# A change to a kernel

A Trainium2 kernel in raw Bass. Each change is traced through the code before it is run; then its result is given, and at the end why.

## The inputs

From the reference program:

~~~python
D_MODEL = 1024
BATCH = 1
SEQ = 256
DEPTH = 2
N_MIXERS = 2
N_CONV = (DEPTH + 1) // 2
N_NSA = DEPTH // 2
CONV_WIDTH = 31
HEAD_DIM = 64
N_HEADS = D_MODEL // HEAD_DIM
N_KV = 4
GROUP = N_HEADS // N_KV
CMP_BLOCK = 32
CMP_STRIDE = 16
CMP_HIDDEN = 256
SLC_BLOCK = 64
N_SEL = 16
WINDOW = 512
Q_BLOCK = 32
ROPE_THETA = 10000.0
NSA_IN = N_HEADS * HEAD_DIM + 6 * N_KV * HEAD_DIM + 3 * N_HEADS
N_GROUPS = 4
EXPERTS_PER_GROUP = 8
N_EXPERTS = N_GROUPS * EXPERTS_PER_GROUP
EXPERT_TOPK = 2
D_EXPERT = 512
EXPERT_BLOCK = 256
PLE_DIM = 256
EPS = 1e-6
NEG = -1e30
kernel_name = "hybrid_conv_nsa_hmoe_ple"
_drawn_inputs = setup_inputs
def setup_inputs(seed: int = 0) -> dict:
    key = jax.random.key(seed)
    ks = iter(jax.random.split(key, 40))
    D, F = D_MODEL, D_EXPERT
    def nrm(shape, fan_in):
        return jax.random.normal(next(ks), shape, jnp.float32) * (fan_in ** -0.5)
    def gain(shape):
        return 1.0 + 0.02 * jax.random.normal(next(ks), shape, jnp.float32)
    def small(shape, s=0.02):
        return s * jax.random.normal(next(ks), shape, jnp.float32)
    x = jax.random.normal(next(ks), (BATCH, SEQ, D), jnp.float32)
    p = jax.random.normal(next(ks), (DEPTH, BATCH, SEQ, PLE_DIM), jnp.float32)
    offset = jax.random.randint(next(ks), (BATCH, 1), 0, 1024, dtype=jnp.int32)
    positions = (offset + jnp.arange(SEQ, dtype=jnp.int32)[None, :]).astype(jnp.int32)
    return {
        "x": x, "p": p, "positions": positions,
        "g_mix": gain((DEPTH, D)), "g_ffn": gain((DEPTH, D)), "g_ple": gain((DEPTH, D)),
        "conv_w_pw1": nrm((N_CONV, D, 2 * D), D), "conv_b_pw1": small((N_CONV, 2 * D)),
        "conv_w_dw": nrm((N_CONV, CONV_WIDTH, D), CONV_WIDTH), "conv_b_dw": small((N_CONV, D)),
        "conv_ln_g": gain((N_CONV, D)), "conv_ln_b": small((N_CONV, D)),
        "conv_w_pw2": nrm((N_CONV, D, D), D), "conv_b_pw2": small((N_CONV, D)),
        "nsa_w_in": nrm((N_NSA, D, NSA_IN), D),
        "nsa_q_norm": gain((N_NSA, HEAD_DIM)), "nsa_k_norm": gain((N_NSA, 3, HEAD_DIM)),
        "nsa_cmp_pe": small((N_NSA, 2, CMP_BLOCK, HEAD_DIM), 0.1),
        "nsa_cmp_w1": nrm((N_NSA, 2, CMP_BLOCK * HEAD_DIM, CMP_HIDDEN), CMP_BLOCK * HEAD_DIM),
        "nsa_cmp_w2": nrm((N_NSA, 2, CMP_HIDDEN, HEAD_DIM), CMP_HIDDEN),
        "nsa_w_out": nrm((N_NSA, N_HEADS * HEAD_DIM, D), N_HEADS * HEAD_DIM),
        "moe_w_rg": nrm((DEPTH, D, N_GROUPS), D), "moe_b_rg": small((DEPTH, N_GROUPS), 0.01),
        "moe_w_re": nrm((DEPTH, D, N_EXPERTS), D), "moe_b_re": small((DEPTH, N_EXPERTS), 0.01),
        "moe_w_gate": nrm((DEPTH, N_EXPERTS, D, F), D), "moe_w_up": nrm((DEPTH, N_EXPERTS, D, F), D),
        "moe_w_down": nrm((DEPTH, N_EXPERTS, F, D), F),
        "ple_w_proj": nrm((DEPTH, PLE_DIM, D), PLE_DIM), "ple_w_gate": nrm((DEPTH, D, D), D),
    }
def setup_inputs(seed=0):
    import zlib
    import numpy as np
    out = dict(_drawn_inputs(seed))
    spreads = {}
    factors = {'g_ple': 8.0, 'nsa_q_norm': 8.0, 'nsa_k_norm': 8.0, 'moe_b_rg': 2.769, 'moe_b_re': 4.107}
    for name, (base, spread) in spreads.items():
        noise = np.random.default_rng([zlib.crc32(name.encode()), seed]).standard_normal(out[name].shape)
        drawn = base * np.exp(spread * noise) if base else spread * noise
        out[name] = __import__('jax').numpy.asarray(drawn.astype(out[name].dtype))
    for name, factor in factors.items():
        out[name] = (out[name] * factor).astype(out[name].dtype)
    return out
~~~

## The kernel

This version passes the check below. Parts that the changes do not touch are left out, as marked.

~~~python
from contextlib import ExitStack
import numpy as np
import concourse.bass as bass
from concourse import mybir
ALU = mybir.AluOpType
ACT = mybir.ActivationFunctionType
F32 = mybir.dt.float32
I32 = mybir.dt.int32
AX = mybir.AxisListType
P = 128
DEPTH = 2
D = 1024
T = 256
NT = T // P
KD = D // P
TAPS = 31
HEADS, DH, NKV = 16, 64, 4
CMP_STRIDE, CMP_BLOCK, CMP_HID = 16, 32, 256
NC_ = T // CMP_STRIDE - 1
NG, NE, NEG_E = 4, 32, 8
# ... lines 21 to 39 left out
ROW_MIX, ROW_FFN, ROW_PLE, ROW_BPW1, ROW_BDW, ROW_LNG, ROW_LNB, NROWS = 0, 16, 32, 48, 64, 72, 80, 88
def build(nc, x, p, positions, g_mix, g_ffn, g_ple, conv_w_pw1, conv_b_pw1, conv_w_dw, conv_b_dw,
# ... lines 42 to 44 left out
    with ExitStack() as ctx:
        def sb(name, shape, dt=F32):
            return ctx.enter_context(nc.sbuf_tensor(name, shape, dt))
        def sem(name):
            return ctx.enter_context(nc.semaphore(name))
        PS = ctx.enter_context(nc.psum_tensor("PS", [P, 8, 512], F32))
        ring = sb("ring", [P, 2, 12288])
        wb = sb("wb", [P, 3, 4096])
        h = sb("h", [P, NT, D])
        hn = sb("hn", [P, NT, D])
        xnT = sb("xnT", [P, KD, T])
        ppw = sb("ppw", [P, 4096])
        ident = sb("ident", [P, P])
        ones = sb("ones", [P, P])
        upper = sb("upper", [P, P])
        cmask = sb("cmask", [P, 2, P])
        vecT = sb("vecT", [P, NROWS])
        g8 = sb("g8", [P, 2, 8])
        wr = sb("wr", [P, DEPTH, KD, NG + NE])
        rowb = sb("rowb", [1, DEPTH * (NG + NE)])
        rstd = sb("rstd", [P, 2, NT])
        iot = sb("iot", [P, 32])
        ioti = sb("ioti", [P, 32], I32)
        nhalf = sb("nhalf", [P, 1])
        colp = sb("colp", [P, 1])
        xtot = sb("xtot", [P, 1])
        tab = sb("tab", [P, 2, NE], I32)
        A = sb("arena", [P, 4480])
# ... lines 73 to 110 left out
        cg = rt(8).rearrange("p (t e) -> p t e", t=2)
        og = rt(8).rearrange("p (t e) -> p t e", t=2)
        lm = rt(64).rearrange("p (t e) -> p t e", t=2)
# ... lines 114 to 129 left out
        kcB = carve(128).rearrange("p (g u n) -> p g u n", g=NKV, u=2)
# ... lines 131 to 138 left out
        mka = carve(2 * NC_).rearrange("p (t n) -> p t n", t=2)
        mk1 = carve(2 * NC_).rearrange("p (t n) -> p t n", t=2)
# ... lines 141 to 151 left out
        prow = carve(512)
        mu, var = prow[:, 0:256], prow[:, 256:512]
        wdw = carve(8 * TAPS).rearrange("p (c w) -> p c w", c=8)
        accb = [carve(256) for _ in range(2)]
        dgb = carve(2 * PE_TAPS * P).rearrange("p (b i q) -> p b i q", b=2, i=PE_TAPS)
        pac = [ppw[:, 2304:2560], ppw[:, 2560:2816]]
        ptm = ppw[:, 2816:3072]
# ... lines 159 to 164 stand in the diff
        pT2 = eqr
        def w_gu(s):
            return ring[:, s, 0:8192].rearrange("p (g k f) -> p g k f", g=2, k=8)
        def w_dn(s):
            return ring[:, s, 8192:12288].rearrange("p (f c d) -> p f c d", f=2, c=2)
        def dense(buf):
            return buf.rearrange("p (k n) -> p k n", k=KD)
        WB = [wb[:, i, :] for i in range(3)]
        R0 = [ring[:, 0, 4096 * i:4096 * (i + 1)] for i in range(3)]
        R1 = [ring[:, 1, 4096 * i:4096 * (i + 1)] for i in range(3)]
        PW1 = [WB[0], WB[1], WB[2], R1[0]]
        PW2 = [R1[1], R1[2]]
        w_last = WB[1].rearrange("p (k f) -> p k f", k=8)
        cv0 = ppw[:, 0:KD * (T + TAPS - 1)].rearrange("p (k q) -> p k q", k=KD)
        cT = hn[:, :, :].rearrange("p t (k q) -> p (t k) q", q=T)
        S = ring[:, 1, :]
# ... lines 181 to 187 left out
        OT = S[:, 0:2048].rearrange("p (k q) -> p k q", k=8)
# ... lines 189 to 192 left out
        qT = hn[:, :, :].rearrange("p t (k q) -> p (t k) q", q=T)
        kT = xnT[:, :, :].rearrange("p (s g) q -> p s g q", s=2)
        x_in, vec_in, misc_in, p_in = sem("x_in"), sem("vec_in"), sem("misc_in"), sem("p_in")
# ... lines 196 to 203 left out
        in_in = [sem(f"in_in{i}") for i in range(5)]
# ... lines 205 to 209 left out
        const_ok = sem("const_ok")
# ... lines 211 to 214 left out
        pw1_mm, sig_ok, glu_ok, conv_ok, lnmm, ln_c, ln_sq, ln_r, silu_ok, out_mm = [
            sem(s) for s in ("pw1_mm", "sig_ok", "glu_ok", "conv_ok", "lnmm", "ln_c", "ln_sq",
                             "ln_r", "silu_ok", "out_mm")]
# ... lines 218 to 241 left out
        s_mm, s_max, s_exp, s_fac, s_scl, t_mm, pt_dve, pt_act, o_mm, o_ok = [
            sem(s) for s in ("s_mm", "s_max", "s_exp", "s_fac", "s_scl", "t_mm", "pt_dve", "pt_act", "o_mm",
                             "o_ok")]
        block = ctx.enter_context(nc.Block())
        @block.sync
        def _(sp):
# ... lines 248 to 259 left out
            def experts(L):
                with sp.Fori(1, NE // 2 - L) as it:
                    for s in range(2):
                        sp.wait_ge(slot_free, it * 2 + (s - 1 + NE * L))
                        expert(L, it * 2 + s, s)
                if L == 1:
                    sp.wait_ge(slot_free, NE + NE - 3)
                    expert(1, NE - 2, 0)
                    sp.wait_ge(slot_free, NE + NE - 2)
                    gate_up_load(1, NE - 1, R1[1], 1, gu_in[1])
                    down_load(1, NE - 1, R1[2], dn_in[1])
            def embeddings(L):
                sp.dma_start(pin, p[L, 0].rearrange("(t q) d -> q t d", q=P)).then_inc(p_in, 16)
# ... lines 273 to 285 stand in the diff
                    o = P * (c0 % 4)
                    sp.dma_start(dense(PW1[2 * (c0 // 4) + g])[:, :, o:o + P * (c1 - c0)], w).then_inc(pw1_in[i], 16)
# ... lines 288 to 293 stand in the diff
            sp.wait_ge(pw1_mm, 8)
            sp.dma_start(dense(WB[2]), cols(nsa_w_in[0], 2)).then_inc(in_in[2], 16)
            gate_up_load(0, 1, R1[0], 0, gu_in[1])
            sp.wait_ge(conv_ok, KD)
            embeddings(0)
            sp.wait_ge(out_mm, 4)
            gate_up_load(0, 1, R1[1], 1, gu_in[1])
            down_load(0, 1, R1[2], dn_in[1])
            experts(0)
            sp.wait_ge(slot_free, NE - 1)
            for n, b in ((3, 0), (4, 1), (0, 2)):
                sp.dma_start(dense(R0[b]), cols(nsa_w_in[0], n)).then_inc(in_in[n], 16)
            sp.wait_ge(slot_free, NE)
            sp.wait_ge(wT_ok, NE + 1)
# ... lines 308 to 314 left out
            sp.dma_start(dense(WB[0]), cols(nsa_w_in[0], 1)).then_inc(in_in[1], 16)
            sp.wait_ge(pl_mm, 4)
            sp.dma_start(WB[1].rearrange("p (j n) -> p j n", j=16),
# ... lines 318 to 321 left out
            sp.dma_start(WB[2].rearrange("p (j n) -> p j n", j=16),
                         nsa_cmp_w1[0, 1].rearrange("(j p) n -> p j n", p=P)).then_inc(w2_in[1], 16)
            sp.wait_ge(q_mm, 4)
            sp.dma_start(dense(WB[0]), cols(nsa_w_out[0], 0)).then_inc(in_in[0], 16)
            sp.wait_ge(c1_mm, 1)
            sp.dma_start(dense(WB[1]), cols(nsa_w_out[0], 1)).then_inc(in_in[1], 16)
            expert(1, 0, 0)
            sp.wait_ge(c1_mm, 2)
            sp.dma_start(dense(WB[2]), cols(ple_w_gate[1], 0)).then_inc(ple_in[0], 16)
            down_load(1, 1, R1[2], dn_in[1])
            sp.wait_ge(o_mm, 8)
            embeddings(1)
            sp.wait_ge(out_mm, 8)
            gate_up_load(1, 1, R1[0], 0, gu_in[1])
            gate_up_load(1, 1, R1[1], 1, gu_in[1])
            sp.dma_start(dense(WB[0]), cols(ple_w_gate[1], 1)).then_inc(ple_in[1], 16)
            gate_up_load(1, NE - 1, WB[1], 0, last_in)
            experts(1)
            for t in range(NT):
                sp.wait_ge(h_dve, H_DVE[6] - 2 + 2 * t)
                sp.dma_start(out[0, t * P:(t + 1) * P, :], h[:, t, :]).then_inc(out_st, 16)
            sp.wait_ge(out_st, 16 * NT)
        PLE_W = [[WB[0], WB[1]], [WB[2], WB[0]]]
        @block.tensor
        def _(pe):
            def norm_T(a, t):
                pe.wait_ge(hn_act if t else hn_dve, a + 1)
                for k in range(KD):
                    i = pe.transpose(PS[:, 4 + 2 * t + k // 4, (k % 4) * P:(k % 4 + 1) * P],
                                     hn[:, t, k * P:(k + 1) * P], ident[:, :])
# ... lines 352 to 355 left out
            def tokens_out(w, bank, t, done, a=None, lhs=xnT, start=True):
                for k in range(KD):
                    if a is not None:
                        xnT_ready(a, k, t)
                    i = pe.matmul(PS[:, bank, :], lhs[:, k, t * P:(t + 1) * P], w[:, k, :],
                                  start=start and k == 0, stop=(k == KD - 1))
                i.then_inc(done, 1)
            def embeddings_T(L):
                pe.wait_ge(p_in, 16 * (L + 1))
                for c in range(2):
                    for t in range(NT):
                        i = pe.transpose(PS[:, 4, (2 * c + t) * P:(2 * c + t + 1) * P], pin[:, t, c * P:(c + 1) * P], ident[:, :])
                i.then_inc(ptr, 1)
# ... lines 369 to 377 left out
            pe.wait_ge(const_ok, 1)
            pe.wait_ge(vec_in, 16 * N_VEC)
            pe.transpose(PS[:, 0, 0:NROWS], prow[0:NROWS, 0:P], ident[0:NROWS, 0:NROWS]).then_inc(vtr, 1)
            for c in range(2):
                i = pe.transpose(PS[:, 1, c * 8:c * 8 + 8], prow[0:8, P + c:P + 256:2], ident[0:8, 0:8])
            i.then_inc(vtr, 1)
            for c in range(KD):
                i = pe.transpose(PS[:, 2, c * TAPS:(c + 1) * TAPS], wdw_rows[:, c * P:(c + 1) * P],
                                 ident[0:TAPS, 0:TAPS])
# ... lines 387 to 389 left out
            def taps(c):
# ... lines 391 to 394 left out
                for i_ in range(PE_TAPS):
                    w = TAPS - PE_TAPS + i_
                    i = pe.matmul(PS[:, 4 + c % 2, 0:T], dgb[:, c % 2, i_, :], cv0[:, c, w:w + T],
                                  start=(i_ == 0), stop=(i_ == PE_TAPS - 1))
                i.then_inc(tap_mm, 1)
            def channel_sum(c):
                pe.wait_ge(conv_ok, c + 1)
                i = pe.matmul(PS[:, 6, 0:T], ones[:, :], cT[:, c, :], start=(c == 0), stop=(c == KD - 1))
                if c == KD - 1:
                    i.then_inc(lnmm, 1)
            for c in range(KD):
# ... lines 406 to 411 left out
                for g in range(2):
                    w = dense(PW1[2 * (c // 4) + g])
                    for k in range(KD):
                        xnT_ready(0, k, 1)
                        i = pe.matmul(PS[:, c % 4, g * T:(g + 1) * T], w[:, k, (c % 4) * P:(c % 4 + 1) * P],
# ... lines 417 to 423 left out
            for n in range(2):
                for t in range(NT):
                    pe.matmul(PS[:, 2 * n + t, :], ones[0:1, :], bpw2[:, 512 * n:512 * (n + 1)], start=True, stop=False)
            for c in range(KD - 3, KD):
                channel_sum(c)
            for c in range(KD):
                pe.wait_ge(ln_sq, c + 1)
                i = pe.matmul(PS[:, 7, 0:T], ones[:, :], xnT[:, c, :], start=(c == 0), stop=(c == KD - 1))
            i.then_inc(lnmm, 1)
            for n in range(2):
                pe.wait_ge(w2_in[n], 16)
                for t in range(NT):
                    if (n, t) == (1, 1):
                        embeddings_T(0)
                    for k in range(KD):
                        pe.wait_ge(silu_ok, k + 1)
                        i = pe.matmul(PS[:, 2 * n + t, :], cT[:, k, t * P:(t + 1) * P], dense(PW2[n])[:, k, :],
                                      start=False, stop=(k == KD - 1))
                    i.then_inc(out_mm, 1)
            embedding_product(0, 0, 0)
            embedding_product(0, 0, 1)
            def gather(lhs):
                for t in range(NT):
                    for j in range(4):
                        i = pe.matmul(PS[32 * j:32 * j + 32, BGX, 0:Q4], lhs[:, t, :], hn[:, t, Q4 * j:Q4 * (j + 1)],
# ... lines 449 to 480 left out
            def moe(L):
# ... lines 482 to 484 left out
                pe.wait_ge(misc_in, 16 * N_MISC)
# ... lines 486 to 586 left out
            for t in range(NT):
                for s in range(2):
                    pe.wait_ge(in_in[3 + s], 16)
# ... lines 590 to 599 left out
            pe.wait_ge(in_in[2], 16)
# ... lines 601 to 605 left out
            def q_products(t):
                for n in range(2):
                    pe.wait_ge(in_in[n], 16)
# ... lines 609 to 613 left out
            for s in range(2):
                for g in range(NKV):
                    i = pe.transpose(PS[:, s, g * P:(g + 1) * P], xp[:, s, g, :, :].rearrange("p u e -> p (u e)"), ident[:, :])
                i.then_inc(xpt_mm, 1)
            for s in range(2):
                i = pe.transpose(PS[:, 7, 16 * s:16 * s + 16], pei[0:16, s, :], ident[0:16, 0:16])
            i.then_inc(xpt_mm, 1)
            q_products(1)
            for s in range(2):
                pe.wait_ge(w2_in[s], 32)
                pe.wait_ge(B_ok, s + 1)
                w1 = (WB[1] if s == 0 else WB[2]).rearrange("p (j n) -> p j n", j=16)
# ... lines 626 to 628 left out
            def mlp_out(s):
# ... lines 630 to 632 left out
                for c in range(2):
                    i = pe.transpose(PS[:, 0, 256 + 64 * c:256 + 64 * c + 60], h1v[s][0:60, c * P:(c + 1) * P], ident[0:60, 0:60])
# ... lines 635 to 639 left out
                else:
                    for c in range(2):
                        for g in range(4):
                            for q in range(4):
                                i = pe.matmul(PS[32 * q:32 * q + NC_, 1, 256 + 64 * g:256 + 64 * g + 64], h1T[:, c, NC_ * g:NC_ * (g + 1)],
                                              w2c[:, 1, c, :], start=(c == 0 and g == 0), stop=(c == 1), skip_group_check=True)
                i.then_inc(kc_mm, 1)
            def k_T(b):
                for kk in range(2):
                    for t in range(NT):
                        m = 4 * (b // 2) + 2 * (b % 2) + kk
                        i = pe.transpose(PS[:, 6 + b % 2, (2 * kk + t) * P:(2 * kk + t + 1) * P], rotk[:, t, m, :, :], ident[:, :])
# ... lines 652 to 657 left out
            for b in range(4):
                for kk in range(2):
                    for t in range(NT):
                        hp = 2 * b + kk
                        i = pe.transpose(PS[:, 2 + b, (2 * kk + t) * P:(2 * kk + t + 1) * P],
                                         rotq[:, t, 2 * hp:2 * hp + 2, :], ident[:, :])
# ... lines 664 to 669 left out
            pe.transpose(PS[:, 0, 384:444], kcx[0:60, 2:4, :], ident[0:60, 0:60]).then_inc(kct_mm, 1)
            def scores(hp):
                g = hp // 2
                if hp > 0:
                    pe.wait_ge(s_max, 9 * hp - 1)
# ... lines 675 to 680 left out
            def probs_T(hp):
# ... lines 682 to 686 left out
                for n in range(12):
                    i_, s, q = n // 6, (n // 3) % 2, n % 3
                    src = Pb[:, hp % 2, i_, 128 * s:128 * s + 128] if q == 0 else \
                        Pb[:, hp % 2, i_, 256 + 256 * s + 128 * (q - 1):256 + 256 * s + 128 * q]
                    i = pe.transpose(PS[:, 4 + n // 4, (n % 4) * P:(n % 4 + 1) * P], src, ident[:, :])
                    if n % 4 == 3:
                        i.then_inc(t_mm, 1)
            def pv(hp):
# ... lines 695 to 697 left out
                if hp > 0:
                    pe.wait_ge(o_ok, hp)
# ... lines 700 to 706 left out
                for i_ in range(2):
                    hd = 2 * hp + i_
                    r = slice(32 * (hd % 4), 32 * (hd % 4) + NC_)
                    i = pe.matmul(PS[64 * i_:64 * i_ + 64, 7, 0:256], vcr[r, g, :], PcT[r, hd // 4, :],
                                  start=False, stop=True, skip_group_check=True)
                i.then_inc(o_mm, 1)
# ... lines 713 to 722 left out
            pe.wait_ge(sc_p, 1)
            for t in range(NT):
                for c in range(4):
                    i = pe.transpose(PS[:, 4 + c // 2, (2 * (c % 2) + t) * P:(2 * (c % 2) + t + 1) * P], Pc[:, t, 4 * c:4 * c + 4, :], ident[:, :])
            i.then_inc(sct_mm, 1)
            pe.wait_ge(pct_ok, 2)
# ... lines 729 to 743 stand in the diff
        @block.gpsimd
        def _(pool):
            g = nc.gpsimd
            own = [0]
            def link(i):
                own[0] += 1
                i.then_inc(c_pool, 1)
                pool.wait_ge(c_pool, own[0])
            link(g.memset(ident[:, :], 0.0))
            link(g.affine_select(out=ident[:, :], in_=ident[:, :], compare_op=ALU.not_equal, fill=1.0, base=0,
# ... lines 754 to 765 left out
            g.tensor_copy(colp[:, :], ioti[:, 0:1]).then_inc(const_ok, 1)
            def rsqrt(n, x):
                pool.wait_ge(var_ok, n)
                g.tensor_tensor(x, x, nhalf[0:x.shape[0], 0:1].broadcast_to(list(x.shape)), ALU.pow).then_inc(rs_ok, 1)
            def build_block(c32, cc, to_sel, to_wT, count, base, s_ok, w_ok, rows=None):
# ... lines 771 to 776 left out
                if rows is not None:
                    pool.wait_ge(row_dve, rows)
                    pool.wait_ge(row_act, rows)
# ... lines 780 to 820 left out
            for c in range(KD):
# ... lines 822 to 824 left out
                for i_ in range(POOL_TAPS):
                    w = TAPS - PE_TAPS - POOL_TAPS + i_
                    u = cv0[:, c, w:w + T]
# ... lines 828 to 847 left out
            for t in range(NT):
                for m, f in ((mka, NEG), (mk1, 0.0)):
                    link(g.affine_select(out=m[:, t, :], in_=m[:, t, :], compare_op=ALU.is_ge, fill=f,
                                         base=t * P - (CMP_BLOCK - 1), pattern=[[-CMP_STRIDE, NC_]], channel_multiplier=1))
# ... lines 852 to 864 left out
        def _(act):
            own = [0]
            def link(i):
                own[0] += 1
                i.then_inc(c_act, 1)
                act.wait_ge(c_act, own[0])
# ... lines 871 to 885 left out
                i.then_inc(xt_act, 1)
            def norm(a, row, then=None):
                norm_half(a)
                if then is not None:
                    then()
                if a == 0:
# ... lines 892 to 909 stand in the diff
                if c >= 2:
                    act.wait_ge(glu_ok, c - 1)
                nc.scalar.activation(sgm[c % 2], PS[:, c % 4, T:2 * T], ACT.Sigmoid,
                                     bias=vecT[:, ROW_BPW1 + 8 + c:ROW_BPW1 + 9 + c]).then_inc(sig_ok, 1)
                if c >= 2:
                    act.wait_ge(tap_mm, c - 1)
                for i_ in range(PE_TAPS):
# ... lines 917 to 927 stand in the diff
                                     bias=vecT[:, ROW_LNB + c:ROW_LNB + c + 1]).then_inc(silu_ok, 1)
            def moe(L):
                a = 3 * L + 1
                act.wait_ge(ptr, L + 1)
                nc.scalar.copy(pT2, PS[:, 4, :].rearrange("p (c q) -> p c q", c=2)).then_inc(pT_ok, 1)
                def products(n):
                    for t in range(NT):
                        act.wait_ge(pp_mm, 4 * L + 2 * n + t + 1)
                        nc.scalar.copy(pp[:, t, 512 * n:512 * (n + 1)], PS[:, 2 * n + t, :]).then_inc(pp_ok, 1)
                norm(a, ROW_FFN + 8 * L, lambda: products(0))
# ... lines 938 to 943 left out
                nc.scalar.copy(wrow, PS[:, 7, :].rearrange("p (a q) -> p a q", a=2)).then_inc(row_act, 1)
                g0 = (NE + 1) * L
                act.wait_ge(ga_mm, g0 + 1)
                nc.scalar.copy(xg, PS[:, BGX, 0:Q4]).then_inc(xg_ok, 1)
                with act.Fori(0, NE // 2) as it:
                    for s in range(2):
# ... lines 950 to 952 left out
                        nc.scalar.activation(gs[64:128, :], PS[0:64, BGU, 0:256], ACT.Silu).then_inc(sil_ok, 1)
                        act.wait_ge(ga_mm, gi)
                        nc.scalar.copy(xg, PS[:, BGX, 0:Q4]).then_inc(xg_ok, 1)
                        act.wait_ge(y_mm, n)
                        nc.scalar.copy(ysb, PS[:, BY, 0:Q4]).then_inc(y_ok, 1)
# ... lines 958 to 961 left out
                        with act.If(more > 0):
                            with act.Fori(0, more) as r:
                                c = before + r + 1
                                act.wait_ge(X["x_ga"], c)
                                nc.scalar.copy(xg, PS[:, BGX, 0:Q4]).then_inc(X["x_xg"], 1)
                                act.wait_ge(X["x_gu"], c)
                                nc.scalar.activation(gs[64:128, :], PS[0:64, BGU, 0:256], ACT.Silu).then_inc(X["x_sil"], 1)
                                act.wait_ge(X["x_y"], c)
                                nc.scalar.copy(ysb, PS[:, BY, 0:Q4]).then_inc(X["x_ysb"], 1)
                act.wait_ge(slot_free, NE * (L + 1))
                for j in (1, 3):
                    nc.scalar.copy(h[:, :, Q4 * j:Q4 * (j + 1)],
                                   PS[:, ACC + j, :].rearrange("p (t q) -> p t q", t=2)).then_inc(h_act, 1)
                norm(a + 1, ROW_PLE + 8 * L)
# ... lines 976 to 980 left out
                for t in range(NT):
                    for n in range(2):
                        act.wait_ge(pl_mm, 4 * L + 2 * t + n + 1)
                        nc.scalar.activation(hn[:, t, 512 * n:512 * (n + 1)], PS[:, 2 * n + t, :], ACT.Sigmoid).then_inc(pl_sig, 1)
                        if (t, n) == (1, 0) and L == 0:
                            xnT_copy(3, ROW_MIX + 8, 0)
            moe(0)
            norm_half(3)
            for t in range(NT):
                for s in range(2):
                    act.wait_ge(kv_dve, 2 * t + s + 1)
                    nc.scalar.copy(vv[:, t, s, :], PS[:, 2 + 2 * s + t, 256:512]).then_inc(kv_act, 1)
                    if (t, s) == (0, 0):
                        xnT_copy(3, ROW_MIX + 8, 1)
            act.wait_ge(gate_mm, 1)
            nc.scalar.activation(gt, PS[:, 6, 0:128].rearrange("p (t c) -> p t c", t=2)[:, :, 0:48], ACT.Sigmoid).then_inc(gate_ok, 1)
            for u in range(2):
                act.wait_ge(xp_mm, u + 1)
                nc.scalar.copy(xp[:, :, :, u, :], PS[:, u, :].rearrange("p (s g e) -> p s g e", s=2, g=4)).then_inc(xp_ok, 1)
            def squares_and_root(i, t, lo, n):
# ... lines 1001 to 1004 left out
                nc.scalar.activation(ssn[:, 24:24 + n], ssn[:, 24:24 + n], ACT.Sqrt).then_inc(root_ok, 1)
            for t in range(NT):
                squares_and_root(t, t, 16, 8)
            for t in range(NT):
                for n in range(2):
                    act.wait_ge(q_mm, 2 * t + n + 1)
                    nc.scalar.copy(raw[:, t, 8 * n:8 * n + 8, :],
# ... lines 1012 to 1018 left out
            def h1T_copy(s):
                act.wait_ge(c1_t, s + 1)
                nc.scalar.copy(h1T[:, :, 0:60], PS[:, 0, 256:384].rearrange("p (c n) -> p c n", c=2)[:, :, 0:60]).then_inc(c1_T, 1)
            def kT_copy(b, n):
                act.wait_ge(qt_mm, n)
                nc.scalar.copy(kT[:, b // 2, 2 * (b % 2):2 * (b % 2) + 2, :],
# ... lines 1025 to 1030 left out
            for b in range(4):
                act.wait_ge(qt_mm, 3 + b)
                nc.scalar.copy(qT[:, 2 * b:2 * b + 2, :], PS[:, 2 + b, :].rearrange("p (k q) -> p k q", k=2)).then_inc(qt_act, 1)
# ... lines 1034 to 1037 left out
            act.wait_ge(const_ok, 1)
            for q in range(4):
                i = nc.scalar.copy(vcr[32 * q:32 * q + NC_, :, :], PS[32 * q:32 * q + NC_, 1, 256:512].rearrange("p (g e) -> p g e", g=4))
            i.then_inc(vcr_ok, 1)
            def exps(hp):
                act.wait_ge(s_max, 8 * (hp + 1) + (hp + 1))
# ... lines 1044 to 1054 left out
            nc.scalar.activation(Pc[:, :, :, 0:NC_], Pc[:, :, :, 0:NC_], ACT.Exp, scale=SCALE).then_inc(sc_e, 1)
            act.wait_ge(sct_mm, 1)
            nc.scalar.copy(PcT[:, 0:2, :], PS[:, 4, :].rearrange("p (k q) -> p k q", k=2)).then_inc(pct_ok, 1)
            for hp in range(8):
                if hp >= 2:
                    act.wait_ge(o_mm, hp - 1)
                for b in (1, 2):
                    act.wait_ge(t_mm, 3 * hp + b + 1)
                    nc.scalar.copy(pT[:, hp % 2, 512 * b:512 * (b + 1)], PS[:, 4 + b, :]).then_inc(pt_act, 1)
                if hp < 7:
                    exps(hp + 1)
                act.wait_ge(o_mm, hp + 1)
                nc.scalar.copy(OT[:, hp, :], PS[:, 7, 0:256]).then_inc(o_ok, 1)
            moe(1)
        @block.vector
        def _(dve):
            v = nc.vector
            own = [0]
            def link(i):
                own[0] += 1
                i.then_inc(c_dve, 1)
                dve.wait_ge(c_dve, own[0])
            def bc(ap, dims):
                return ap.broadcast_to(dims)
# ... lines 1079 to 1090 left out
            def xnT_copy(a, row, t):
                dve.wait_ge(tr_ok, 4 * a + 2 * t + 1)
                v.tensor_tensor(xnT[:, 0:4, t * P:(t + 1) * P], PS[:, 4 + 2 * t, :].rearrange("p (k q) -> p k q", k=4),
                                bc(vecT[:, row:row + 4].unsqueeze(2), [P, 4, P]), ALU.mult).then_inc(xt_dve, 1)
# ... lines 1095 to 1113 left out
            norm(0, ROW_MIX)
            def glu(c):
                dve.wait_ge(sig_ok, c + 1)
                v.scalar_tensor_tensor(out=cv0[:, c, TAPS - 1:], in0=PS[:, c % 4, 0:T],
                                       scalar=vecT[:, ROW_BPW1 + c:ROW_BPW1 + c + 1], in1=sgm[c % 2],
                                       op0=ALU.add, op1=ALU.mult).then_inc(glu_ok, 1)
            glu(0)
            for c in range(KD):
# ... lines 1122 to 1125 left out
                for w in range(nv):
                    o = cT[:, c, :] if w % 2 == 0 else accb[0]
                    u = cv0[:, c, w:w + T]
                    if w == 0:
                        i = v.tensor_scalar(o, u, wdw[:, c, w:w + 1], vecT[:, ROW_BDW + c:ROW_BDW + c + 1], ALU.mult, ALU.add)
# ... lines 1131 to 1143 left out
                link(v.tensor_tensor(accb[1], PS[:, 4 + c % 2, 0:T], pac[c % 2], ALU.add))
# ... lines 1145 to 1148 left out
            link(v.tensor_scalar(mu, PS[:, 6, 0:T], 1.0 / D, None, ALU.mult))
# ... lines 1150 to 1152 left out
            v.tensor_scalar(var, PS[:, 7, 0:T], 1.0 / D, EPS, ALU.mult, ALU.add).then_inc(root_in, 1)
# ... lines 1154 to 1158 left out
            for n in range(2):
                for t in range(NT):
                    dve.wait_ge(out_mm, 2 * n + t + 1)
                    hs = h[:, t, 512 * n:512 * (n + 1)]
                    v.tensor_tensor(hs, PS[:, 2 * n + t, :], hs, ALU.add).then_inc(h_dve, 1)
            def first_of(vals, mx_, onehot, idx, n, d):
                link(v.tensor_reduce(mx_, vals, AX.X, ALU.max))
                link(v.tensor_tensor(d, vals, bc(mx_.unsqueeze(2), [P, 2, n]), ALU.subtract))
                link(v.tensor_scalar(onehot, d, 0.0, -BIGI, ALU.is_equal, ALU.mult))
                link(v.tensor_tensor(onehot, onehot, bc(iot[:, 0:n].unsqueeze(1), [P, 2, n]), ALU.add))
                link(v.tensor_reduce(idx, onehot, AX.X, ALU.min))
                link(v.tensor_tensor(onehot, onehot, bc(idx.unsqueeze(2), [P, 2, n]), ALU.is_equal))
            def xgT_copy(dst, L):
                gain = g8[:, :, 4 * L:4 * L + 4].rearrange("p c j -> p j c").unsqueeze(3)
                return v.tensor_tensor(dst.rearrange("p (j c) s -> p j c s", c=2),
                                       PS[:, BGX, Q4:Q4 + 256].rearrange("p (c j s) -> p j c s", c=2, j=4),
                                       bc(gain, [P, 4, 2, SLOTS]), ALU.mult)
# ... lines 1176 to 1179 left out
            def moe(L):
                a = 3 * L + 1
                norm(a, ROW_FFN + 8 * L)
                dve.wait_ge(rt_mm, L + 1)
                link(v.tensor_copy(R, PS[:, BGU, 0:128].rearrange("p (t e) -> p t e", t=2)[:, :, 0:36]))
                lg, le = R[:, :, 0:NG], R[:, :, NG:]
                link(v.tensor_reduce(sm[:, 0, :], lg, AX.X, ALU.max))
                v.tensor_tensor(dg, lg, bc(sm[:, 0, :].unsqueeze(2), [P, 2, NG]), ALU.subtract).then_inc(rt_d, 1)
                dve.wait_ge(rt_d, 2 * L + 1)
                link(v.tensor_scalar(og, dg, 0.0, -BIGI, ALU.is_equal, ALU.mult))
                link(v.tensor_tensor(og, og, bc(iot[:, 0:NG].unsqueeze(1), [P, 2, NG]), ALU.add))
                link(v.tensor_reduce(sm[:, 1, :], og, AX.X, ALU.min))
# ... lines 1192 to 1202 stand in the diff
                v.tensor_tensor(Cc, O1, O2, ALU.add).then_inc(rt_c, 1)
                v.tensor_tensor(sm[:, 3, :], sm[:, 6, :], sm[:, 2, :], ALU.subtract).then_inc(rt_d, 1)
                dve.wait_ge(rt_e, 2 * L + 2)
                link(v.tensor_reduce(sm[:, 8, :], eg, AX.X, ALU.add))
                link(v.tensor_scalar(sm[:, 9, :], sm[:, 4, :], 1.0, None, ALU.add))
                link(v.tensor_tensor(sm[:, 8, :], sm[:, 8, :], sm[:, 9, :], ALU.mult))
# ... lines 1209 to 1221 left out
                for m in range(2, T // SLOTS):
# ... lines 1223 to 1268 left out
                norm(a + 1, ROW_PLE + 8 * L)
# ... lines 1270 to 1272 left out
                for t in range(NT):
                    for n in range(2):
# ... lines 1275 to 1286 left out
                        if (t, n) == (1, 0) and L == 0:
                            xnT_copy(3, ROW_MIX + 8, 0)
# ... lines 1289 to 1293 left out
            def trig_args():
                dve.wait_ge(misc_in, 16 * N_MISC)
                dve.wait_ge(att_in, 16 * N_ATT)
                link(v.tensor_copy(posf[:, 0:2], posi[:, 0:2]))
                link(v.tensor_copy(posf[0:60, 2:3], posi[0:60, 2:3]))
                tc2, kc2 = tcc[0:60, 0:64].rearrange("p (f e) -> p f e", f=2), tcc[0:60, 64:128].rearrange("p (f e) -> p f e", f=2)
                for rows, dst, k, pos in ((P, trig[:, 0], trk[:, 0], posf[:, 0:1]), (P, trig[:, 1], trk[:, 1], posf[:, 1:2]),
                                          (60, tc2, kc2, posf[0:60, 2:3])):
                    v.tensor_scalar(dst, bc(invb[0:rows, :].unsqueeze(1), [rows, 2, DH // 2]), pos, None, ALU.mult).then_inc(c_dve, 1)
                    own[0] += 1
                dve.wait_ge(c_dve, own[0])
                for dst, k in ((trig, trk), (tcc[0:60, 0:64], tcc[0:60, 64:128])):
                    four = len(dst.shape) == 4
                    cos_d, cos_k = (dst[:, :, 0, :], k[:, :, 0, :]) if four else (dst[:, 0:32], k[:, 0:32])
                    link(v.tensor_scalar(k, dst, float(1 / (2 * np.pi)), None, ALU.mult))
                    link(v.tensor_scalar(cos_k, cos_k, 0.25, None, ALU.add))
                    reduce_angles(dst, k)
                    link(v.tensor_scalar(cos_d, cos_d, float(np.pi / 2), None, ALU.add))
                    v.tensor_scalar(dst, dst, PI_LO, -PI_LO, ALU.min, ALU.max).then_inc(trig_ok, 1)
            def gain_tables(dst, tr, gains, n):
# ... lines 1314 to 1316 left out
                for f, lo, gl in ((0, 0, 0), (0, 32, 32), (1, 32, 0)):
                    v.tensor_tensor(dst(f, lo), tr(f), g(gl), ALU.mult).then_inc(c_dve, 1)
                    own[0] += 1
                v.scalar_tensor_tensor(out=dst(1, 0), in0=tr(1), scalar=-1.0, in1=g(32), op0=ALU.mult, op1=ALU.mult).then_inc(c_dve, 1)
# ... lines 1321 to 1350 left out
            for i_, (t, lo, n) in enumerate(((0, 16, 8), (1, 16, 8), (0, 0, 16), (1, 0, 16))):
# ... lines 1352 to 1361 left out
                for m, lo2, nn in (((0, 0, 16),) if lo == 0 else ((1, 16, 4), (2, 20, 4))):
                    x_ = raw[:, t, lo2:lo2 + nn, :]
                    tA = bc(tcos[:, t, 0, m, :].unsqueeze(1), [P, nn, 64])
                    dst = rotq[:, t, :, :] if m == 0 else rotk[:, t, 4 * (m - 1):4 * m, 0, :]
                    tmp = rot_tmp[:, 0:64 * nn].rearrange("p (m e) -> p m e", m=nn)
                    v.tensor_tensor(dst, x_, tA, ALU.mult).then_inc(c_dve, 1)
# ... lines 1368 to 1409 left out
            for u in range(2):
                r = slice(64 * u, 64 * u + 64)
                v.tensor_copy(kcB[r, :, u, 0:NC_], PS[r, 0, 384:444].rearrange("p (g n) -> p g n", g=NKV)).then_inc(kcT_ok, 1)
            def maxes(hp):
# ... lines 1414 to 1416 left out
                for i_ in range(2):
                    for t in range(NT):
                        for s in range(2):
# ... lines 1420 to 1422 left out
                            v.tensor_tensor_reduce(Pb[:, hp % 2, i_, 256 * t + w * s:256 * t + w * (s + 1)],
                                                   PS[:, 2 * t + i_, w * s:w * (s + 1)], mk, 1.0, NEG, ALU.add, ALU.max,
                                                   mx[:, hp % 2, n:n + 1]).then_inc(s_max, 1)
                dve.wait_ge(s_max, 9 * hp + 8)
                v.tensor_scalar(nmx[:, hp % 2, :], mx[:, hp % 2, :], -SCALE, None, ALU.mult).then_inc(s_max, 1)
# ... lines 1428 to 1456 left out
            v.tensor_tensor(pc3, pc3, bc(cst[:, 0, :].unsqueeze(2), [P, 32, NC_]), ALU.subtract).then_inc(sc_d, 1)
# ... lines 1458 to 1465 left out
            v.tensor_tensor(Pc[:, :, :, 0:NC_], Pc[:, :, :, 0:NC_], bc(mk1.unsqueeze(2), [P, 2, 16, NC_]), ALU.mult).then_inc(sc_p, 1)
            dve.wait_ge(sct_mm, 1)
            v.tensor_copy(PcT[:, 2:4, :], PS[:, 5, :].rearrange("p (k q) -> p k q", k=2)).then_inc(pct_ok, 1)
            for hp in range(8):
# ... lines 1470 to 1472 left out
                if hp >= 2:
                    dve.wait_ge(o_mm, hp - 1)
# ... lines 1475 to 1477 left out
            for n in range(2):
                for t in range(NT):
                    dve.wait_ge(out_mm, 4 + 2 * n + t + 1)
# ... lines 1481 to 1503 left out
~~~

## The check

Each version is built for the chip and then run in the instruction-level simulator with its race detector on. The run must end, and the outputs must be finite and agree with the reference within bounds. A version can fail by a data race, a semaphore race, a deadlock, NaN or inf, wrong values, a read of memory that it has not written, or a refusal by the build. The simulator fills memory that was never written with NaN and refuses most reads of bytes that still belong to an earlier tile. The race detector takes semaphore waits and drains, with what follows from them, as order. Queue order serves between TensorE's matmuls and transposes, except in the row-tile case below; on another engine it does not order a compute instruction's write after an earlier compute instruction's read, whatever the distance. It also counts as data races, when nothing orders them, two engines on one PSUM bank and 32-partition quadrant, reads included; two matmuls from different row tiles of one tiling mode into one bank and quadrant; and two Pool instructions in which different Q7 cores both read or both write the same 16 partitions, the cores being counted from each operand's start partition. A wait on an engine's compute instruction covers its earlier compute instructions. Most reads of SBUF or PSUM bytes last written under another tensor's name are refused, padding included.

## Change 1, to the kernel above

~~~diff
--- before.py
+++ after.py
@@ -159,6 +159,7 @@
         bpw2 = carve(1024)[0:1, :]
         wdw_rows = ppw[0:TAPS, 3072:4096]
         posi = sb("posi", [P, 4], I32)
+        warm = sb("warm", [P, 1])
         pp = ppw[:, 0:2048].rearrange("p (t d) -> p t d", t=NT)
         wproj = ppw[:, 2048:4096].rearrange("p (c d) -> p c d", c=2)
         pin = ppw[:, 0:512].rearrange("p (t d) -> p t d", t=NT)
@@ -273,13 +274,6 @@
                 sp.dma_start(wproj, ple_w_proj[L].rearrange("(c p) d -> p c d", p=P)).then_inc(proj_in, 16)
             for t in range(NT):
                 sp.dma_start(h[:, t, :], x[0, t * P:(t + 1) * P, :]).then_inc(x_in, 16)
-            for r, v in ((ROW_MIX, g_mix), (ROW_FFN, g_ffn), (ROW_PLE, g_ple), (ROW_BPW1, conv_b_pw1),
-                         (ROW_BDW, conv_b_dw), (ROW_LNG, conv_ln_g), (ROW_LNB, conv_ln_b)):
-                rows = v.shape[0] * v.shape[1] // P
-                sp.dma_start(prow[r:r + rows, 0:P], v.rearrange("l (r c) -> (l r) c", c=P)).then_inc(vec_in, 16)
-            sp.dma_start(prow[0:8, P:P + 256], g_ffn.rearrange("l (r c) -> (l r) c", c=256)).then_inc(vec_in, 16)
-            sp.dma_start(wdw_rows, conv_w_dw[0]).then_inc(vec_in, 16)
-            sp.dma_start(bpw2, conv_b_pw2).then_inc(vec_in, 16)
             for i, (c0, c1) in enumerate(PW1_PARTS):
                 for g in range(2):
                     w = conv_w_pw1[0].rearrange("(k p) n -> p k n", p=P)[:, :, D * g + P * c0:D * g + P * c1]
@@ -288,6 +282,18 @@
             for n in range(2):
                 sp.dma_start(dense(PW2[n]), cols(conv_w_pw2[0], n)).then_inc(w2_in[n], 16)
             expert(0, 0, 0)
+            def small(dst, src):
+                sp.dma_start(dst, src, allow_slow_non_contiguous=True).then_inc(misc_in, 16)
+            for L in range(DEPTH):
+                small(wr[:, L, :, 0:NG], moe_w_rg[L].rearrange("(k p) n -> p k n", p=P))
+                small(wr[:, L, :, NG:], moe_w_re[L].rearrange("(k p) n -> p k n", p=P))
+                small(rowb[0:1, 36 * L:36 * L + NG], moe_b_rg[L:L + 1, :])
+                small(rowb[0:1, 36 * L + NG:36 * (L + 1)], moe_b_re[L:L + 1, :])
+            for t in range(NT):
+                small(posi[:, t:t + 1], positions[0:1, t * P:(t + 1) * P].rearrange("o q -> q o"))
+            for g in range(NKV):
+                small(posi[NC_ * g:NC_ * (g + 1), 2:3],
+                      positions[0:1, CMP_BLOCK - 1:T:CMP_STRIDE].rearrange("o q -> q o"))
             sp.wait_ge(pw1_mm, 4)
             for n in range(2):
                 sp.dma_start(dense(WB[n]), cols(ple_w_gate[0], n)).then_inc(ple_in[n], 16)
@@ -729,15 +735,23 @@
             for hp in range(8):
                 if 0 < hp < 7:
                     scores(hp + 1)
+                if hp == 7:
+                    pe.wait_ge(o_ok, 7)
+                    pe.wait_ge(s_max, 9 * hp + 8)
+                    for n in range(2):
+                        pe.wait_ge(in_in[n], 32)
+                        for t in range(NT):
+                            for k in range(7):
+                                pe.matmul(PS[:, 2 * n + t, :], OT[:, k, t * P:(t + 1) * P], dense(WB[n])[:, k, :],
+                                          start=(k == 0), stop=False)
+                    embeddings_T(1)
                 probs_T(hp)
                 pv(hp)
             pe.wait_ge(o_ok, 8)
             for n in range(2):
-                pe.wait_ge(in_in[n], 32)
-                for t in range(NT):
-                    if (n, t) == (1, 1):
-                        embeddings_T(1)
-                    tokens_out(dense(WB[n]), 2 * n + t, t, out_mm, lhs=OT)
+                for t in range(NT):
+                    pe.matmul(PS[:, 2 * n + t, :], OT[:, 7, t * P:(t + 1) * P], dense(WB[n])[:, 7, :],
+                              start=False, stop=True).then_inc(out_mm, 1)
             embedding_product(1, 0, 0)
             embedding_product(1, 0, 1)
             moe(1)
@@ -892,18 +906,13 @@
                     act.wait_ge(vec_ok, 3)
                 for t in range(NT):
                     xnT_copy(a, row, t)
-            def fill2(dst, src):
-                act.dma_start(dst, src, allow_slow_non_contiguous=True).then_inc(misc_in, 16)
-            for L in range(DEPTH):
-                fill2(wr[:, L, :, 0:NG], moe_w_rg[L].rearrange("(k p) n -> p k n", p=P))
-                fill2(wr[:, L, :, NG:], moe_w_re[L].rearrange("(k p) n -> p k n", p=P))
-                fill2(rowb[0:1, 36 * L:36 * L + NG], moe_b_rg[L:L + 1, :])
-                fill2(rowb[0:1, 36 * L + NG:36 * (L + 1)], moe_b_re[L:L + 1, :])
-            for t in range(NT):
-                fill2(posi[:, t:t + 1], positions[0:1, t * P:(t + 1) * P].rearrange("o q -> q o"))
-            for g in range(NKV):
-                fill2(posi[NC_ * g:NC_ * (g + 1), 2:3],
-                      positions[0:1, CMP_BLOCK - 1:T:CMP_STRIDE].rearrange("o q -> q o"))
+            for r, v in ((ROW_MIX, g_mix), (ROW_FFN, g_ffn), (ROW_PLE, g_ple), (ROW_BPW1, conv_b_pw1),
+                         (ROW_BDW, conv_b_dw), (ROW_LNG, conv_ln_g), (ROW_LNB, conv_ln_b)):
+                rows = v.shape[0] * v.shape[1] // P
+                act.dma_start(prow[r:r + rows, 0:P], v.rearrange("l (r c) -> (l r) c", c=P)).then_inc(vec_in, 16)
+            act.dma_start(prow[0:8, P:P + 256], g_ffn.rearrange("l (r c) -> (l r) c", c=256)).then_inc(vec_in, 16)
+            act.dma_start(wdw_rows, conv_w_dw[0]).then_inc(vec_in, 16)
+            act.dma_start(bpw2, conv_b_pw2).then_inc(vec_in, 16)
             norm(0, ROW_MIX)
             for c in range(KD):
                 act.wait_ge(pw1_mm, c + 1)
@@ -917,11 +926,15 @@
                     w = TAPS - PE_TAPS + i_
                     i = nc.scalar.activation(dgb[:, c % 2, i_, :], ident[:, :], ACT.Copy, scale=wdw[:, c, w:w + 1])
                 i.then_inc(dg_ok, 1)
+            act.wait_ge(const_ok, 1)
+            link(nc.scalar.copy(warm[:, :], ident[:, 0:1]))
             for c in range(KD):
                 act.wait_ge(ln_c, c + 1)
                 nc.scalar.activation(xnT[:, c, :], cT[:, c, :], ACT.Square).then_inc(ln_sq, 1)
+            link(nc.scalar.activation(warm[:, :], warm[:, :], ACT.Sqrt))
             act.wait_ge(root_in, 1)
             nc.scalar.activation(var, var, ACT.Sqrt).then_inc(root_ok, 1)
+            link(nc.scalar.activation(warm[:, :], warm[:, :], ACT.Silu))
             for c in range(KD):
                 act.wait_ge(ln_r, c + 1)
                 nc.scalar.activation(cT[:, c, :], cT[:, c, :], ACT.Silu, scale=vecT[:, ROW_LNG + c:ROW_LNG + c + 1],
@@ -1192,11 +1205,8 @@
                 link(v.tensor_tensor(og, og, bc(sm[:, 1, :].unsqueeze(2), [P, 2, NG]), ALU.is_equal))
                 link(v.tensor_scalar(cg, og, -1.0, -NEG, ALU.add, ALU.mult))
                 for t in range(NT):
-                    grp = [P, NG, NEG_E]
                     link(v.tensor_tensor(lm[:, t, :].rearrange("p (g e) -> p g e", g=NG), le[:, t, :].rearrange("p (g e) -> p g e", g=NG),
-                                         bc(og[:, t, :].unsqueeze(2), grp), ALU.mult))
-                    link(v.tensor_tensor(lm[:, t, :].rearrange("p (g e) -> p g e", g=NG), lm[:, t, :].rearrange("p (g e) -> p g e", g=NG),
-                                         bc(cg[:, t, :].unsqueeze(2), grp), ALU.add))
+                                         bc(cg[:, t, :].unsqueeze(2), [P, NG, NEG_E]), ALU.add))
                 first_of(lm, sm[:, 2, :], O1, sm[:, 5, :], NE, dd)
                 link(v.scalar_tensor_tensor(out=lm, in0=O1, scalar=NEG, in1=lm, op0=ALU.mult, op1=ALU.add))
                 first_of(lm, sm[:, 6, :], O2, sm[:, 7, :], NE, dd)
~~~

### Trace

1. The diff, hunk by hunk.
 - Adds `warm`, [P, 1] F32, in SBUF.
 - SP: ten `vec_in` DMAs (`prow`, `wdw_rows`, `bpw2`) leave its queue.
 - SP: fourteen `misc_in` DMAs (`wr`, `rowb`, `posi`) join after `expert(0, 0, 0)`.
 - PE: at `hp == 7`, before `probs_T(7)` and `pv(7)`, there are new waits (`o_ok` 7, `s_max` 71, `in_in[n]` 32), 28 matmuls into banks 0 to 3, and `embeddings_T(1)` into bank 4. After the loop only the k = 7 matmuls remain.
 - ACT: issues the `vec_in` DMAs in place of the `misc_in` ones.
 - ACT: three linked activations on `warm`, around the layer-norm squares and root.
 - DVE: the router mask becomes `le + cg` instead of `le * og + cg`.

2. Space for `warm`. The printed `sb` tensors add up in bytes per partition. `ring` 98304, `wb` 49152, and `h`, `hn`, `xnT` 24576 give 172032. `ppw` 16384 gives 188416. `ident`, `ones`, `upper` 1536 and `cmask` 1024 give 190976. `vecT` 352, `g8` 64, `wr` 2304, `rowb` 288, `rstd` 16, the two `iot` tensors 256, three columns 12 and `tab` 256 give 194524. The arena's 17920 and `posi` 16 give 212460. The Trainium skill's SBUF page gives about 208 KiB usable, or 212992. Four more bytes fit the printed sum with a few hundred left. Lines 73 to 110 and others are omitted, so the total cannot be completed; a small risk stays.

3. `vec_in` count. The seven looped DMAs plus three make ten, both before and after. PE waits `pe.wait_ge(vec_in, 16 * N_VEC)`, the full total, so partial counts from DMAs in flight cannot satisfy it. ACT issues them before `norm(0, ROW_MIX)`, whose `vec_ok` wait depends on them. That order has no cycle.

4. `misc_in` count. Two layers times four, plus two and four, is fourteen, as before. The readers wait `16 * N_MISC` on PE and DVE. SP's issue point follows loads, and its next wait, `pw1_mm` 4, comes after it. Could `pw1_mm` 4 depend on `misc_in`? The first printed PE wait on it is in `moe`, later. The strided sources carry `allow_slow_non_contiguous=True` as they did on ACT. This closes.

5. ACT warm-ups. `warm` is first written by `nc.scalar.copy(warm[:, :], ident[:, 0:1])` after `act.wait_ge(const_ok, 1)`. Pool gives `const_ok` after its linked writes of `ident`. The two in-place activations are each preceded and followed by a `link`, so `c_act` orders write before read. Column 0 of `ident` is 0 or 1; Sqrt keeps it so and Silu stays finite. No other engine is shown using `warm`. These instructions look sound.

6. Router. `cg = (og - 1) * 1e30` is 0 for the chosen group and -1e30 elsewhere. `le + cg` equals `le` in the chosen group. Elsewhere a logit of order one is absorbed by -1e30 in fp32, which gives what `0 + cg` gave. Each link still orders `lm` before `first_of`. The values agree.

7. PE, banks 0 to 3 at `hp == 7`. `scores(7)` is issued at hp = 6 and writes banks that `maxes(7)` reads through `PS[:, 2 * t + i_, ...]`. That head pair makes eight reductions, taking `s_max` from 63 to 71, and `9 * hp + 8` is 71. The new matmuls therefore start after the last reduction. `scores` uses the same rule, `9 * hp - 1`. The bank reuse closes.

8. PE, operands of those matmuls. `OT[:, k, ...]` for k = 0 to 6 comes from ACT's `nc.scalar.copy(OT[:, hp, :], PS[:, 7, 0:256]).then_inc(o_ok, 1)`, one per head pair. `o_ok` 7 covers k 0 to 6. SP loads `in_in[0]` after `q_mm` 4 and `in_in[1]` after `c1_mm` 1; both come before its `o_mm` wait, so `in_in[n]` 32 can be reached.

9. Accumulation. Each bank 0 to 3 gets `start=(k == 0)` once and later `start=False, stop=True` for k = 7. Between them, `probs_T(7)` writes banks 4 to 6 and `pv(7)` bank 7. The Trainium skill's PSUM page says a `first_mm` clears bits only in its own bank, so the open groups keep their sums. This closes.

10. `embeddings_T(1)` at its new place. Its first line is `pe.wait_ge(p_in, 16 * (L + 1))`, which is 32. Who raises `p_in` to 32? `embeddings(L)` on SP gives one increment of 16 per call: L = 0 makes 16, L = 1 makes 32. SP calls the second one here: `sp.wait_ge(o_mm, 8)` and then `embeddings(1)`. Can `o_mm` reach 8 before PE passes its wait?

11. The `o_mm` trips. `pv(hp)` ends with `i.then_inc(o_mm, 1)`. After `pv(0)` it is 1, after `pv(3)` it is 4, after `pv(6)` it is 7. Lines 695 to 697 and 700 to 706 are omitted, so could `pv` count more? ACT does `act.wait_ge(o_mm, hp + 1)` before copying finished bank 7 for pair hp, which matches one per pair. The eighth increment is `pv(7)`. PE's stream at hp = 7 is now the partial products, `embeddings_T(1)`, `probs_T(7)`, `pv(7)`. PE stops on `p_in` 32 with `o_mm` at 7; SP stops on `o_mm` 8 with `p_in` at 16. Each needs the other.

12. Could another path free them? SP's queue is blocked ahead of the `p` load, and the only printed `p_in` increment is in `embeddings`. ACT next needs `t_mm` of pair 7 from `probs_T(7)`, behind PE's wait. The diff leaves the SP wait unchanged. Formerly `embeddings_T(1)` stood after `pv(7)`, where `o_mm` was already 8. The cycle is fixed by program order and holds on every schedule.

13. Bank 4 beyond the cycle. Even with `p_in` met, `embeddings_T(1)` writes `PS[:, 4, ...]` and `probs_T(7)` then transposes n = 0 to 3 into bank 4. ACT reads `pT2` from `PS[:, 4, :]` only in `moe(1)`, so it would take attention probabilities. That is a wrong-value fault, but execution never gets there.

14. Weighing. The certain cycle between PE on `p_in` 32 and SP on `o_mm` 8 is met in the attention tail of layer 1. The clobbered bank 4 lies after it. The moved DMAs, warm-ups and router change show no earlier fault; unseen SBUF allocations leave a slight build risk. The forecast is a deadlock.

Verdict before the run: it deadlocks (chance of passing: 2 in 100).

### Result

The version deadlocked.

~~~text
DeadlockException: Deadlock detected!
simulate(): machine quiescent with 26 timeline(s) still parked — deadlock:
  core 0 I-155: parked on SemWait { wait: SyncWait { sync_type: semaphore, id: 252, ant_name: Some("o_mm"), wait_mode: sem_ge_imm, wait_value: Some(8), wait_reg: None }, receive_overhead_ns: 0 }
  core 0 I-1893: parked on SemWait { wait: SyncWait { sync_type: semaphore, id: 103, ant_name: Some("p_in"), wait_mode: sem_ge_imm, wait_value: Some(32), wait_reg: None }, receive_overhead_ns: 29 }
  core 0 I-3403: parked on SemWait { wait: SyncWait { sync_type: semaphore, id: 145, ant_name: Some("var_ok"), wait_mode: sem_ge_imm, wait_value: Some(10), wait_reg: None }, receive_overhead_ns: 35 }
[cut]
~~~

## Trying a fix

Step 11 found this cycle: I-155 is SP waiting for `o_mm` 8, and I-1893 is PE waiting for `p_in` 32 ahead of `pv(7)`. The message is cut. `embeddings_T(1)` must follow `pv(7)`; its former place, at (n, t) = (1, 1), also spares bank 4.

~~~diff
--- before.py
+++ after.py
@@ -745,5 +745,4 @@
                                 pe.matmul(PS[:, 2 * n + t, :], OT[:, k, t * P:(t + 1) * P], dense(WB[n])[:, k, :],
                                           start=(k == 0), stop=False)
-                    embeddings_T(1)
                 probs_T(hp)
                 pv(hp)
@@ -751,4 +750,6 @@
             for n in range(2):
                 for t in range(NT):
+                    if (n, t) == (1, 1):
+                        embeddings_T(1)
                     pe.matmul(PS[:, 2 * n + t, :], OT[:, 7, t * P:(t + 1) * P], dense(WB[n])[:, 7, :],
                               start=False, stop=True).then_inc(out_mm, 1)
~~~

`pv(7)` now raises `o_mm` to 8 before PE asks for `p_in` 32, so SP can load `pin`. The transposes reach bank 4 after the probabilities of pair 7 have been used, and `ptr` keeps its count. The early matmuls keep banks 0 to 3 open, guarded by `s_max` 71. The remaining risk is a fault in the tail or in `moe(1)` that the deadlock hid, which seems small. Chance of passing: 88 in 100.

The patched version passed the check.

The run confirms that the cycle is gone and that the early products and the other hunks pass together; the patched version was not run on a chip. The patch cures the fault. It gives up only the earlier place of `embeddings_T(1)`. Straight after the `hp` loop would be another place. At either place, that the copies out of bank 4 for pair 7 are done by then rests on waits in the left-out lines of `pv`; for the place in the patch, the passing run agrees. Loading `pin` earlier on SP instead would leave bank 4 to be overwritten by `probs_T(7)`.

## Why change 1 failed

Each queue stops at an unmet wait, and what stands behind it cannot supply the missing count; that rule comes from the code and the message. In the kernel before the change, `embeddings_T(1)` came after the whole `hp` loop, so its wait stood behind every `pv`. A chip would hang too: the Trainium skill's page on debugging hangs names unsatisfiable semaphore waits as a cause.

The trace in hindsight. Steps 10 to 12 decided it, and they hold. Step 2's printed sum of 212460 leaves a few hundred bytes after `warm`, and step 7's `s_max` 71 holds. Step 11 rested partly on the omitted lines of `pv`; the message's parked wait agrees with its count. Step 2's open space doubt is settled, since the failing version reached the simulator. Step 13's second fault, bank 4 overwritten before ACT reads `pT2`, follows from the printed order but never showed in a run; the patched version lacks it, because `embeddings_T(1)` now follows `pv(7)`.

To carry over. When a consumer with a semaphore wait is moved earlier in one engine's stream, find the producer's own gate on the other queue and check that the increments meeting it are not now behind the moved wait. Check also that the moved write's PSUM bank is not reused before its reader runs.
